# A change to a kernel

A Trainium2 kernel in Tile. Each change is traced through the code before it is run; then its result is given, and at the end why.

## The inputs

From the reference program:

~~~python
D_MODEL = 1024
BATCH = 1
SEQ = 512
DEPTH = 2
CTX_LEN = 256
GRID_W = 64
EPS = 1e-6
F_GROUPS = 4
F_GROUP_DIM = D_MODEL // 16
F_WIDTH = F_GROUPS * F_GROUP_DIM
M_HEADS = 4
M_HEAD_DIM = D_MODEL // 16
M_WIDTH = M_HEADS * M_HEAD_DIM
M_CONV_W = 3
M_CHUNK = 128
M_GATES = 2 * 2 * M_HEADS
A_HEADS = 8
A_NOPE = D_MODEL // 16
A_ROPE = D_MODEL // 32
A_V = D_MODEL // 16
A_WIDTH = A_HEADS * A_V
Q_LORA = 3 * D_MODEL // 8
KV_LORA = D_MODEL // 4
ROPE_BASE = 10000.0
Q_BLOCK = 128
D_MIX = F_WIDTH + M_WIDTH + A_WIDTH
IN_SIZES = (F_WIDTH, 2 * M_WIDTH, M_WIDTH, M_WIDTH, M_GATES, Q_LORA, KV_LORA, A_ROPE)
IN_COLS = sum(IN_SIZES)
N_EXPERTS = 16
EC_FACTOR = 2
EXPERT_FF = D_MODEL
kernel_name = "hybrid_fnet_mlstm_mla_ec_diffusion"
_drawn_inputs = setup_inputs
def setup_inputs(seed: int = 0) -> dict:
    key = jax.random.key(seed)
    ks = jax.random.split(key, 24)
    nrm = lambda k, shape, s: jax.random.normal(k, shape, jnp.float32) * s
    L, D = DEPTH, D_MODEL
    return {
        "x": nrm(ks[0], (BATCH, SEQ, D), 1.0),
        "c": nrm(ks[1], (BATCH, D), 1.0),
        "ctx": nrm(ks[2], (BATCH, CTX_LEN, D), 1.0),
        "c_ctx": nrm(ks[3], (D,), 1.0),
        "ada_w": nrm(ks[4], (L, D, 6 * D), 0.5 * D ** -0.5),
        "ada_b": nrm(ks[5], (L, 6 * D), 0.01),
        "norm1_g": 1.0 + nrm(ks[6], (L, D), 0.05),
        "norm2_g": 1.0 + nrm(ks[7], (L, D), 0.05),
        "w_in": nrm(ks[8], (L, D, IN_COLS), D ** -0.5),
        "m_conv_w": nrm(ks[9], (L, M_CONV_W, 2 * M_WIDTH), M_CONV_W ** -0.5),
        "m_conv_b": nrm(ks[10], (L, 2 * M_WIDTH), 0.01),
        "m_ib": nrm(ks[11], (L, 2, M_HEADS), 0.1),
        "m_fb": 3.0 + nrm(ks[12], (L, 2, M_HEADS), 0.5),
        "m_norm_g": 1.0 + nrm(ks[13], (L, M_WIDTH), 0.05),
        "a_qnorm_g": 1.0 + nrm(ks[14], (L, Q_LORA), 0.05),
        "a_wq_up": nrm(ks[15], (L, Q_LORA, A_HEADS * (A_NOPE + A_ROPE)), Q_LORA ** -0.5),
        "a_kvnorm_g": 1.0 + nrm(ks[16], (L, KV_LORA), 0.05),
        "a_wkv_up": nrm(ks[17], (L, KV_LORA, A_HEADS * (A_NOPE + A_V)), KV_LORA ** -0.5),
        "w_out": nrm(ks[18], (L, D_MIX, D), D_MIX ** -0.5),
        "router_w": nrm(ks[19], (L, D, N_EXPERTS), D ** -0.5),
        "e_w_gate": nrm(ks[20], (L, N_EXPERTS, D, EXPERT_FF), D ** -0.5),
        "e_w_up": nrm(ks[21], (L, N_EXPERTS, D, EXPERT_FF), D ** -0.5),
        "e_w_down": nrm(ks[22], (L, N_EXPERTS, EXPERT_FF, D), EXPERT_FF ** -0.5),
        "final_g": 1.0 + nrm(ks[23], (D,), 0.05),
    }
def setup_inputs(seed=0):
    import zlib
    import numpy as np
    out = dict(_drawn_inputs(seed))
    spreads = {}
    factors = {'ctx': 3.354,
     'ada_b': 5.25,
     'norm1_g': 4.107,
     'norm2_g': 3.535,
     'm_conv_b': 8.0,
     'm_ib': 8.0,
     'm_norm_g': 7.721,
     'a_qnorm_g': 8.0,
     'a_kvnorm_g': 8.0}
    for name, (base, spread) in spreads.items():
        noise = np.random.default_rng([zlib.crc32(name.encode()), seed]).standard_normal(out[name].shape)
        drawn = base * np.exp(spread * noise) if base else spread * noise
        out[name] = __import__('jax').numpy.asarray(drawn.astype(out[name].dtype))
    for name, factor in factors.items():
        out[name] = (out[name] * factor).astype(out[name].dtype)
    return out
~~~

## The kernel

This version passes the check below. Parts that the changes do not touch are left out, as marked.

~~~python
import math
from contextlib import ExitStack
import numpy as np
import concourse.bass as bass
import concourse.tile as tile
from concourse import mybir
F = mybir.dt.float32
R = mybir.dt.float32r
U32 = mybir.dt.uint32
AF = mybir.ActivationFunctionType
OP = mybir.AluOpType
AX = mybir.AxisListType
L = 2
D = 1024
TX = 512
TC = 256
T = TX + TC
NT = T // 128
KD = D // 128
NE = 16
CAPX = 64
CAPC = 32
CAP = CAPX + CAPC
SEGS = ((0, TX), (TX, TC))
# ... lines 25 to 27 left out
V_ADAB, V_N1, V_N2, V_CW, V_CB, V_QN, V_KVN, V_MN = 0, 48, 56, 64, 76, 80, 83, 85
# ... lines 29 to 32 left out
MT_MISC, MT_QK, MT_CKV, MT_CQ, MT_O = 0, 1, 5, 7, 10
NMT = 12
def _layout(a):
# ... lines 36 to 47 left out
    cols += list(range(qk0, qk0 + 512)) + list(range(ckv0, ckv0 + 256))
    cols += list(range(cq0, cq0 + 384)) + list(range(o0, o0 + 256))
    wt = w[:, :, cols].reshape(L, KD, 128, NMT // 2, 2, 128)
    o["win"] = wt.transpose(0, 3, 2, 4, 1, 5).reshape(L, NMT // 2, 128, 2048)
    cols = list(range(f0, f0 + 256)) + list(range(v0, v0 + 256))
    wt = w[:, :, cols].reshape(L, KD, 128, 2, 256)
    o["winfv"] = wt.transpose(0, 3, 2, 1, 4).reshape(L, 2, 128, 2048)
    wq = g["a_wq_up"].reshape(L, 3, 128, 8, 96)
    nope = list(range(64))
    rope = [64 + j for j in range(32)]
    rsw = [64 + (j + 16) % 32 for j in range(32)]
    ev = wq[:, :, :, 0::2][..., nope + rope + rsw]
    od = wq[:, :, :, 1::2][..., rope + rsw + nope]
    wq = np.stack([ev, od], 4)
    wq = wq.reshape(L, 3, 128, 2, 2, 2, 128)
    o["wq"] = wq.transpose(0, 3, 2, 4, 5, 1, 6).reshape(L, 2, 128, 1536)
    wkv = g["a_wkv_up"].reshape(L, 2, 128, 8, 128)
    wk = wkv[..., :64].reshape(L, 2, 128, 4, 128).transpose(0, 2, 3, 1, 4).reshape(L, 128, 1024)
    wv = wkv[..., 64:].transpose(0, 2, 1, 3, 4).reshape(L, 128, 1024)
    o["wkv"] = np.concatenate([wv, wk], 2)
    wo = g["w_out"].reshape(L, KD, 128, 4, 2, 128)
    o["wout"] = wo.transpose(0, 3, 2, 4, 1, 5).reshape(L, 4, 128, 2048)
    wr = g["router_w"].reshape(L, KD, 128, NE).transpose(2, 0, 1, 3)
    o["wr"] = wr.reshape(128, L * KD * NE)
    o["eg"], o["eu"], o["ed"] = g["e_w_gate"], g["e_w_up"], g["e_w_down"]
    v = np.zeros((128, NV), np.float32)
    for l in range(L):
        b = l * V_LAYER
        v[:, b + V_ADAB:b + V_ADAB + 48] = g["ada_b"][l].reshape(48, 128).T
        v[:, b + V_N1:b + V_N1 + 8] = g["norm1_g"][l].reshape(8, 128).T
        v[:, b + V_N2:b + V_N2 + 8] = g["norm2_g"][l].reshape(8, 128).T
        v[:, b + V_CW:b + V_CW + 12] = g["m_conv_w"][l].reshape(12, 128).T
        v[:, b + V_CB:b + V_CB + 4] = g["m_conv_b"][l].reshape(4, 128).T
        v[:, b + V_QN:b + V_QN + 3] = g["a_qnorm_g"][l].reshape(3, 128).T
        v[:, b + V_KVN:b + V_KVN + 2] = g["a_kvnorm_g"][l].reshape(2, 128).T
        v[:, b + V_MN:b + V_MN + 2] = g["m_norm_g"][l].reshape(2, 128).T
        for r in (0, 32):
            v[r:r + 8, b + V_IB] = g["m_ib"][l].reshape(8)
            v[r:r + 8, b + V_FB] = g["m_fb"][l].reshape(8)
    v[:, V_FG:V_FG + 8] = g["final_g"].reshape(8, 128).T
    v[:, V_C:V_C + 16:2] = g["c"][0].reshape(8, 128).T
    v[:, V_C + 1:V_C + 16:2] = g["c_ctx"].reshape(8, 128).T
    o["vec"] = v
    return {k: np.ascontiguousarray(a) for k, a in o.items()}
def _constants():
# ... lines 93 to 99 left out
    o["masks"] = m.transpose(1, 0, 2).reshape(128, 256)
# ... lines 101 to 103 left out
    sel = np.zeros((128, 8), f32)
# ... lines 105 to 120 left out
    rows = np.repeat(np.arange(8, dtype=f32), 64)
# ... lines 122 to 129 left out
    one = np.ones((64, T), f32)
# ... lines 131 to 152 left out
def mixed(g, works):
    works = list(works)
    while True:
# ... lines 156 to 162 left out
        if works:
            works.pop(0)()
        yield
def weave(a, b, rate):
# ... lines 167 to 169 left out
            next(g)
        except StopIteration:
            done[i] = True
    while not all(done):
        if not done[0]:
            step(0, a)
        due = rate + due if not done[0] else 1
        while due >= 1 and not done[1]:
            step(1, b)
            due -= 1
XB = 2
RATE = (0.6, 0.8)
# ... lines 182 to 187 stand in the diff
class _Filler:
    def __init__(self, f, layer, j, h):
        self.f, self.layer, self.j, self.h = f, layer, j, h
    def __call__(self):
        self.f(self.layer, self.j, self.h)
class _Kernel:
    def __init__(self, es, tc, io, out):
        self.es, self.tc, self.nc, self.io, self.out = es, tc, tc.nc, io, out
        self.nscr = 0
        nc = self.nc
        sb = self.sb = self.pool("sb", 1)
        self.ps = es.enter_context(tc.tile_pool(name="ps", bufs=2, space=bass.MemoryType.PSUM))
# ... lines 200 to 204 left out
        self.XT = {}
        self.vec = sb.tile([128, NV], F, name="vec")
        nc.sync.dma_start(self.vec, io["vec"])
        self.ident = sb.tile([128, 128], F, name="ident")
        nc.sync.dma_start(self.ident, io["ident"])
        self.sel = sb.tile([128, 664], F, name="sel")
        nc.sync.dma_start(self.sel, io["sel"])
        self.iota = sb.tile([128, 512], F, name="iota")
# ... lines 213 to 222 left out
        self.sq = []
    def pool(self, name, bufs, **kw):
        return self.es.enter_context(self.tc.tile_pool(name=name, bufs=bufs, **kw))
    def big(self):
        return self.ps.tile([128, 1024], F, name="big", tag="big", bufs=3)
    def small(self):
        return self.ps.tile([128, 512], F, name="sm", tag="sm", bufs=2)
    def mm(self, out, a, b, start, stop):
        self.nc.tensor.matmul(out, a, b, start=start, stop=stop)
# ... lines 232 to 234 left out
    def low(self, out, x, h, eng=None):
        (eng or self.nc.vector).tensor_tensor(out=out, in0=x, in1=h.bitcast(F), op=OP.subtract)
    def copy(self, out, x):
        self.nc.scalar.activation(out, x, AF.Copy)
    def vslice(self, l, off, n=1):
        b = l * V_LAYER + off
        return self.vec[:, b:b + n]
# ... lines 242 to 249 left out
        nc.scalar.activation(r, t, AF.Exp, scale=-0.5)
        self.newton(r, v, t)
    def log_sigmoid(self, out, x):
        nc = self.nc
        nc.scalar.activation(out, x, AF.Abs)
        nc.scalar.activation(out, out, AF.Exp, scale=-1.0)
        nc.scalar.activation(out, out, AF.Ln, bias=1.0)
        nc.vector.scalar_tensor_tensor(out, x, 0.0, out, op0=OP.min, op1=OP.subtract)
    def place(self, i, dt=F):
        return self.sb.tile([128, XB, T], dt, name=f"X{i}", tag=f"X{i}", bufs=1)
    def load_x(self, i, src, w=slice(0, T)):
# ... lines 261 to 264 left out
    def scratch(self):
        self.nscr += 1
        return self.ring.tile([128, 1024], R, name="scr", tag=("wH", "wL")[self.nscr % 2], bufs=2)[:, 0:T].bitcast(F)
    def slot(self, dt=F, name="s3"):
        return self.s3.tile([128, T], dt, name=name, tag="s3", bufs=self.nslot)
    def square(self, m, x, w):
        nc = self.nc
        sq = self.slot()
# ... lines 273 to 276 left out
        self.sq = s[0:1] + [sq]
    def rstd_cols(self, nt, dim):
        nc = self.nc
        ps = self.small()
        if self.sq:
# ... lines 282 to 287 left out
            sums = ps[:, 0:2 * nt:2]
        else:
            row = self.sb.tile([128, 128], F, name="row", tag="arow", bufs=2)
            self.copy(row, self.sums[:, 0:128])
            self.tr(ps[:, 0:128], row)
            sums = ps[:, 0:128:32]
# ... lines 294 to 298 left out
    def sum_rows(self, x, w, nt, first, last, scratch):
        sq = scratch()
        self.nc.scalar.activation(sq[:, w], x[:, w], AF.Square)
        self.add_rows(sq, w, nt, first, last)
    def add_rows(self, sq, w, nt, first, last):
        n = 32 * nt
        for g in range(4):
            lo, hi = max(w.start, g * n), min(w.stop, g * n + n)
            if lo < hi:
                self.mm(self.sums[32 * g:32 * g + 32, lo - g * n:hi - g * n], self.ones[:, 0:32], sq[:, lo:hi], first and lo == g * n, last and hi == g * n + n)
# ... lines 309 to 322 left out
    def halves(self, x, w, name="hl"):
        h, lo = self.slot(R, name + "H"), self.slot(R, name + "L")
# ... lines 325 to 327 left out
    def piece(self, src):
        raw = self.arr[:, self.narr % 4, 0:src.shape[1]]
# ... lines 330 to 332 left out
    def split(self, raw, eng=None, pool=None):
        n = raw.shape[1]
        h, lo = ((pool or self.ring).tile([128, 1024], R, name=t, tag=t, bufs=2) for t in ("wH", "wL"))
# ... lines 336 to 339 left out
        for _ in range(n):
            if self.fillers:
                self.fillers.pop(0)()
    def mm3(self, ps, w, h, segs, ks, last=None):
        (wh, wl), (hh, hl) = w, h
        last = ks[-1] if last is None else last
        for i in range(len(ks) + LATE):
            if i < len(ks):
                k = ks[i]
                for a, n in segs:
                    self.mm(ps[:, a:a + n], wh(k), hh(k, a, n), k == 0, False)
                    self.mm(ps[:, a:a + n], wh(k), hl(k, a, n), False, False)
            if i >= LATE:
                k = ks[i - LATE]
                for a, n in segs:
                    self.mm(ps[:, a:a + n], wl(k), hh(k, a, n), False, k == last)
# ... lines 356 to 360 left out
        nc.scalar.activation(cs, c, AF.Exp, scale=-1.0)
# ... lines 362 to 364 left out
    def ada(self, l, j, h, pool=None):
        nc = self.nc
        self.ada_end()
        src = self.io["ada"][l, j, h]
        if pool:
            raw = pool.tile([128, 2048], F, name="raw", tag="raw", bufs=4)
            nc.sync.dma_start(raw, src)
            raw = [raw[:, 0:1024], raw[:, 1024:2048]]
        else:
            raw = [self.piece(src[:, i * 1024:(i + 1) * 1024]) for i in range(2)]
        ps = self.small()
# ... lines 376 to 384 left out
    def ada_end(self):
# ... lines 386 to 390 left out
        bias = self.vslice(l, V_ADAB + 4 * j, 4).unsqueeze(2).to_broadcast([128, 4, 2])
# ... lines 392 to 394 left out
    def md(self, l, b, s):
        return self.mod[l][b // 4][:, b % 4, s:s + 1]
# ... lines 397 to 402 left out
    def attention(self, l):
        nc, io, tc = self.nc, self.io, self.tc
        ctxout = l < L - 1
        segs = SEGS if ctxout else SEGS[:1]
        hi = T if ctxout else TX
        nt = NT if ctxout else 4
        w = slice(0, hi)
        full = slice(0, T)
        with ExitStack() as es:
            P = lambda name, bufs=1, **kw: es.enter_context(tc.tile_pool(name=f"{name}{l}", bufs=bufs, **kw))
# ... lines 413 to 433 left out
            def scale(i):
                for k in range(i * XB, i * XB + XB):
                    t1[k] = self.slot(name="t1")
                    for s, (a, n) in enumerate(SEGS):
                        nc.vector.scalar_tensor_tensor(t1[k][:, a:a + n], self.XT[k][:, a:a + n], self.md(l, 8 + k, s), r[:, a:a + n], op0=OP.mult, op1=OP.mult)
            def norm(i):
                ks = range(i * XB, i * XB + XB)
                for k in ks:
                    hH.append(self.slot(R, "hH"))
                    for s, (a, n) in enumerate(SEGS):
                        nc.scalar.activation(hH[k][:, a:a + n], t1[k][:, a:a + n], AF.Identity, bias=self.md(l, k, s))
                x = self.place(i, R)
                for k in ks:
                    hL.append(x[:, k - ks[0]])
                    for s, (a, n) in enumerate(SEGS):
                        nc.vector.scalar_tensor_tensor(hL[k][:, a:a + n], t1[k][:, a:a + n], self.md(l, k, s), hH[k][:, a:a + n].bitcast(F), op0=OP.add, op1=OP.subtract)
            hh = (lambda k, a, n: hH[k][:, a:a + n], lambda k, a, n: hL[k][:, a:a + n])
            def weights(mt):
                raw = self.piece(io["win"][l, mt // 2][:, 1024 * (mt % 2):1024 * (mt % 2) + 1024])
                return [(lambda x: lambda k: x[:, k * 128:(k + 1) * 128])(x) for x in self.split(raw, nc.gpsimd)]
            def group(mt, sg):
                ws = weights(mt)
                self.fill()
                ps = self.big()
                self.mm3(ps, ws, hh, sg, list(range(KD)))
                return ps
            begun = {}
            def begin():
                for mt in (MT_MISC, MT_QK):
                    begun[mt] = self.big(), weights(mt)
            with tc.tile_pool(name=f"ada{l}", bufs=1, side="right") as ap:
                def product(mt, i):
                    ps, ws = begun[mt]
                    self.mm3(ps, ws, hh, SEGS, range(i * XB, i * XB + XB), KD - 1)
                if l == 0:
                    for h in range(2):
                        self.ada(0, 2, h, ap)
                    self.ada_end()
                    scale(0)
                    scale(1)
                    self.ada(0, 0, 0, ap)
                    begin()
                    self.ada(0, 0, 1, ap)
                    self.ada_end()
                    norm(0)
                    for h in range(2):
                        self.ada(0, 3, h, ap)
                    product(MT_MISC, 0)
                    self.ada_end()
                    norm(1)
                    scale(2)
                    scale(3)
                    self.ada(0, 1, 0, ap)
                    product(MT_QK, 0)
                    product(MT_MISC, 1)
                    self.ada(0, 1, 1, ap)
                    product(MT_QK, 1)
                    self.ada_end()
                    late = (2, 3)
                else:
                    begin()
                    late = range(KD // XB)
                for i in late:
                    if l > 0:
                        scale(i)
                    norm(i)
                    product(MT_MISC, i)
                    product(MT_QK, i)
            esr = ExitStack()
            mp = esr.enter_context(tc.tile_pool(name=f"mp{l}", bufs=1, side="right"))
            masks = mp.tile([128, 2, 128], F, name="masks")
            nc.sync.dma_start(masks.rearrange("p a b -> p (a b)"), io["masks"])
            if l == 0:
                nc.sync.dma_start(self.iota, io["iota"])
            ps = begun[MT_MISC][0]
            gi, gf = self.slot(name="gi"), self.slot(name="gf")
            for dst, q in ((gi, 0), (gf, 32)):
                nc.gpsimd.memset(dst[0:40, :], 0.0)
                src = ps[q:q + 8, :]
                nc.vector.tensor_copy(dst[0:8, 0:TC], src[:, TX:T])
                nc.vector.tensor_copy(dst[0:8, TC:T], src[:, 0:TX])
                nc.vector.tensor_copy(dst[32:40, :], src[:, 0:T][:, ::-1])
            krr = self.slot(name="krr")
            self.copy(krr[64:128, :], ps[64:128, 0:T])
            qk = []
            for m in range(4):
                ps = begun[MT_QK][0] if m == 0 else group(MT_QK + m, SEGS)
                cv = self.slot(name="cv")
                tap = lambda j: self.vslice(l, V_CW + 4 * j + m)
                nc.scalar.activation(cv, ps[:, 0:T], AF.Identity, scale=tap(1), bias=self.vslice(l, V_CB + m))
                for a, n in SEGS:
                    nc.vector.scalar_tensor_tensor(cv[:, a + 1:a + n], ps[:, a:a + n - 1], tap(0), cv[:, a + 1:a + n], op0=OP.mult, op1=OP.add)
                    nc.vector.scalar_tensor_tensor(cv[:, a:a + n - 1], ps[:, a + 1:a + n], tap(2), cv[:, a:a + n - 1], op0=OP.mult, op1=OP.add)
                ex = self.slot(name="ex")
                self.log_sigmoid(ex, cv)
                nc.scalar.activation(ex, ex, AF.Exp)
                nc.vector.scalar_tensor_tensor(ex, cv, 0.125 if m >= 2 else 1.0, ex, op0=OP.mult, op1=OP.mult)
                qk.append(ex)
            def tokmajor(j, nts, put):
                parts = [self.split(self.piece(io["winfv"][l, j][:, 1024 * i:1024 * i + 1024]), None if i else nc.gpsimd) for i in range(2)]
                for t in range(nts):
                    ps = self.small()[:, 0:256]
                    sl = slice(t * 128, (t + 1) * 128)
                    for k in range(KD):
                        wh, wl = parts[k // 4]
                        c = slice(k % 4 * 256, k % 4 * 256 + 256)
                        self.mm(ps, hH[k][:, sl], wh[:, c], k == 0, False)
                        self.mm(ps, hH[k][:, sl], wl[:, c], False, False)
                        self.mm(ps, hL[k][:, sl], wh[:, c], False, k == KD - 1)
                    put(t, ps)
                    yield
            va = mp.tile([128, NT, 4, 65], F, name="va")
            nc.gpsimd.memset(va, 1.0)
            y = [None] * 8
            def rest():
                def ckv(m):
                    ps = group(MT_CKV + m, SEGS)
                    ckvT.append(self.slot(name="ckvT"))
                    self.copy(ckvT[m], ps[:, 0:T])
                def cq(m):
                    ps = group(MT_CQ + m, segs)
                    cqT.append(self.slot(name="cqT"))
                    self.copy(cqT[m][:, w], ps[:, w])
                def gate(m):
                    ps = group(MT_O + m, segs)
                    self.log_sigmoid(so[m][:, w], ps[:, w])
                    nc.scalar.activation(so[m][:, w], so[m][:, w], AF.Exp)
# ... lines 561 to 591 left out
            P = lambda name: self.em.enter_context(tc.tile_pool(name=f"{name}{l}", bufs=1, side="right"))
# ... lines 593 to 601 left out
    def out_proj(self, l, y, segs, loaded, done):
        hl = [lambda k, a, n, i=i: y[k][i][:, a:a + n] for i in range(2)]
        for m in range(KD):
            raw = self.piece(self.io["wout"][l, m // 2][:, m % 2 * 1024:m % 2 * 1024 + 1024])
            ws = [(lambda x: lambda k: x[:, k * 128:(k + 1) * 128])(x) for x in self.split(raw, self.nc.gpsimd)]
# ... lines 607 to 614 left out
    def mlstm_rows(self, l, mp, gi, gf):
# ... lines 616 to 627 left out
        M = rw("M")
# ... lines 629 to 639 left out
        def put(dst, q, src, scale=None):
# ... lines 641 to 653 left out
        last = ch(M)[:, :, 127:128].to_broadcast([40, NT, 128])
# ... lines 655 to 669 left out
        ps = self.small()
# ... lines 671 to 683 left out
    def mlstm(self, l, mp, qk, va, masks, nt):
        nc = self.nc
        ast, GT, Md = self.ast, self.GT, self.Md
        order = ((4, 5, 0, 1, 2, 3), (5, 4, 3, 2, 1, 0))
# ... lines 688 to 750 left out
    def mlstm_end(self, l, mp, so, y, nt, w):
        nc, hs = self.nc, self.hs
        ss = mp.tile([128, 3, NT * 4], F, name="ss")
        for t in range(nt):
            sq = mp.tile([128, 4, 64], F, name="sq", tag="kw", bufs=3)
# ... lines 756 to 769 left out
    def fourier(self, l, fH, fL, y, segs, mid):
        nc, io = self.nc, self.io
        raw = self.piece(io["ch"])
        cH, cL = (x.rearrange("p (s b c) -> p s b c", s=2, b=3) for x in self.halves(raw, slice(0, T), "ch"))
        y[0], y[1] = [self.slot(name="ya") for _ in range(2)]
        for s, (a, n) in enumerate(segs):
            step = s + 1
            half = n // 2
            t0, nk = a // 128, n // 128
# ... lines 779 to 801 left out
            for c, (pH, pL) in enumerate(hv):
                for v in range(2):
# ... lines 804 to 808 left out
                    if v == 0:
                        src, lo, hi = ps[:, 0:half + 1], a, a + half + 1
                    else:
                        src, lo, hi = ps[:, half - 1:0:-1], a + half + 1, a + n
# ... lines 813 to 816 left out
    def latents(self, l, src, off, w, dim):
        sq = [self.slot(name="sq") for _ in src]
# ... lines 819 to 821 left out
        self.sums = self.small()
# ... lines 823 to 832 left out
    def rotary_keys(self, krr):
# ... lines 834 to 837 left out
        ps = self.big()
# ... lines 839 to 841 left out
        for r in (slice(64, 128), slice(0, 64)):
            h, lo = self.slot(R, "kh"), self.slot(R, "kl")
# ... lines 844 to 864 left out
    def mla(self, l, y, segs, w, nt, home):
        nc, io, tc = self.nc, self.io, self.tc
        scale = 96.0 ** -0.5
        nq, nkv, kr = self.lat
        with tc.tile_pool(name=f"ma{l}", bufs=1, side="right") as wp:
# ... lines 870 to 877 left out
            def prep(hd):
# ... lines 879 to 893 left out
                at = lambda x: (lambda k: x[:, (3 * h + k) * 128:(3 * h + k + 1) * 128])
# ... lines 895 to 900 left out
            def scores(hd, blk, i):
                (kh, kl), q = ready[hd]
                k0, ksegs = keys(blk)
# ... lines 904 to 917 left out
            def turn(hd, blk, i, pr):
                k0, _ = keys(blk)
# ... lines 920 to 930 left out
            def values(hd, blk):
                k0, _ = keys(blk)
# ... lines 933 to 966 left out
    def route_begin(self, l, segs):
# ... lines 968 to 970 left out
        ws = self.slot(name="ws")[:, 0:256].rearrange("p (k s e) -> p k s e", k=KD, s=2)
# ... lines 972 to 979 left out
        for s in range(len(segs)):
# ... lines 981 to 983 left out
            self.lsh.append(mo.tile([128, NE], F, name=f"lsh{s}"))
# ... lines 985 to 997 left out
    def route_end(self, l, segs):
        nc, mo = self.nc, self.mo
        ctxout = len(segs) > 1
        nt = (segs[-1][0] + segs[-1][1]) // 128
# ... lines 1002 to 1005 left out
        ps = self.small()
# ... lines 1007 to 1026 left out
        ps = self.small()
# ... lines 1028 to 1052 left out
        mv = mo.tile([NE, 4, CAPX], F, name="mv")
        nc.vector.tensor_copy(mv[:, 0, :], val[32:48, :][:, ::-1])
        nc.vector.tensor_scalar(mv[:, 1, :], fx[32:48, :][:, ::-1], 256.0, None, op0=OP.add)
        nc.vector.tensor_tensor(out=mv[:, 2, :], in0=val[0:16, :], in1=mv[:, 0, :], op=OP.is_ge)
        nc.vector.tensor_tensor(out=mv[:, 3, :], in0=fx[0:16, :], in1=mv[:, 1, :], op=OP.subtract)
        nc.vector.tensor_tensor(out=mv[:, 3, :], in0=mv[:, 3, :], in1=mv[:, 2, :], op=OP.mult)
        nc.vector.tensor_tensor(out=fx[0:16, :], in0=mv[:, 3, :], in1=mv[:, 1, :], op=OP.add)
        nc.vector.tensor_tensor(out=val[0:16, :], in0=val[0:16, :], in1=mv[:, 0, :], op=OP.max)
        ps = self.small()
        self.tr(ps[0:64, 0:96], val)
        self.tr(ps[0:64, 96:192], fx)
        gw = mo.tile([128, 3, NE], F, name="gw")
        gx = mo.tile([CAP, NE], U32, name="gx")
        ix = mo.tile([128, NE // 2], F, name="ix")
        ic = mo.tile([128, NE // 4], F, name="ic")
        nc.vector.tensor_copy(gx[0:64, :], ps[0:64, 96:112])
        if ctxout:
            nc.vector.tensor_scalar(gx[64:96, :], ps[0:32, 160:176], float(TX), None, op0=OP.add)
        for q in range(2):
            nc.vector.tensor_copy(ix[64 * q:64 * q + 64, :], ps[0:64, 96 + q:112:2])
        if ctxout:
            for q in range(4):
                nc.vector.tensor_copy(ic[32 * q:32 * q + 32, :], ps[0:32, 160 + q:176:4])
        for q in range(4):
            for b, src in enumerate((ps[0:32, 0:16], ps[32:64, 0:16], ps[0:32, 64:80])[:3 if ctxout else 2]):
                self.copy(gw[32 * q:32 * q + 32, b, :], src)
        self.routed = gw, gx, ix, ic
    def prefetch(self, l):
        i = self.npre
        self.npre += 1
        wn, e, k, c = self.plan[i]
        n = c.stop - c.start
        nk = 2048 // n
        s = i % NRAW
        if s in RING:
            raws = [self.ring.tile([128, 1024], F, name=t, tag=t, bufs=2) for t in ("wH", "wL")]
        elif s in ARR:
            j = 2 * (s - ARR[0])
            raws = [self.arr[:, j:j + 2].rearrange("p a b -> p (a b)")]
        else:
            pool = self.er if s < 4 else self.ring2
            raws = [pool.tile([128, 2048], F, name="raw", tag="raw", bufs=4 if s < 4 else NRAW - 8)]
        per = nk // len(raws)
        blocks = []
        for j, raw in enumerate(raws):
            if NPRE <= i < NRAW:
                self.nc.gpsimd.tensor_copy(raw[0:1, 0:1], self.rows0[0:1, 0:1])
            k0 = k + j * per
            v = raw.rearrange("p (k n) -> p k n", k=per)
            self.nc.sync.dma_start(v, self.io[wn][l, e, k0 * 128:(k0 + per) * 128, c].rearrange("(k p) n -> p k n", p=128))
            blocks += [v[:, i] for i in range(per)]
        self.raws.append(blocks)
    def moe(self, l):
        nc, io, tc = self.nc, self.io, self.tc
        ctxout = l < L - 1
        segs = SEGS if ctxout else SEGS[:1]
        cap = CAP if ctxout else CAPX
        nb = cap // 32
        w = slice(0, T if ctxout else TX)
        nt = NT if ctxout else 4
        hd = self.hd
        gw, gx, ix, ic = self.routed
        with ExitStack() as es:
            P = lambda name, **kw: es.enter_context(tc.tile_pool(name=f"{name}{l}", bufs=1, **kw))
            self.ring2 = P("ring2")
            ep = P("ep")
            pend = []
            def gather(e):
                xe = ep.tile([CAP, D], F, name="xe", tag="xe", bufs=2)
                nc.gpsimd.indirect_dma_start(out=xe[0:cap, :], out_offset=None, in_=hd[:, :], in_offset=bass.IndirectOffsetOnAxis(ap=gx[0:cap, e:e + 1], axis=0))
                return xe
            def turnx(src):
                x = ep.tile([128, KD, CAP], F, name="x", tag="x", bufs=2)
                for i in range(2):
                    ps = self.small()
                    for k in range(4):
                        c = (4 * i + k) * 128
                        self.tr(ps[:, k * 128:k * 128 + cap], src[0:cap, c:c + 128])
                    ks = slice(4 * i, 4 * i + 4)
                    pv = ps.rearrange("p (k c) -> p k c", c=128)[:, :, 0:cap]
                    nc.vector.tensor_tensor(out=x[:, ks, 0:cap], in0=pv, in1=shift[:, ks, 0:cap], op=OP.add)
                return lambda k, b: x[:, k, 32 * b:32 * b + 32]
            def turnh(sg):
                h = ep.tile([128, 3, 2, 128], F, name="h", tag="h", bufs=2)
                hf = h.rearrange("p b j c -> p (b j) c")
                per = 3 if nb == 3 else 4
                for i in range(0, 2 * nb, per):
                    ps = self.small()
                    for k in range(per):
                        self.tr(ps[:, k * 128:(k + 1) * 128], sg[:, (i + k) * 128:(i + k + 1) * 128])
                    self.copy(hf[:, i:i + per], ps[:, 0:per * 128].rearrange("p (k c) -> p k c", c=128))
                return lambda k, b: h[:, b, k % 2, 32 * (k // 2):32 * (k // 2) + 32]
            def product(x, mid=None, rate=None):
                ps = self.big()
                for k in range(KD):
                    if k % 2 == 0:
                        raw = self.raws.pop(0)
                    for b in range(nb):
                        for q in range(4):
                            self.mm(ps[32 * q:32 * q + 32, 256 * b:256 * b + 256], x(k, b), raw[k % 2][:, 256 * q:256 * q + 256],
                                    k == 0 and b % 2 == 0, k == KD - 1 and b in (1, nb - 1))
                    if k % 2 == 1 and self.npre < len(self.plan):
                        self.prefetch(l)
                    if rate and k in rate:
                        for f in pend[:2]:
                            f()
                        del pend[:2]
                    if k == KD - 4 and mid:
                        mid()
                return ps
            def hidden(pg, pu, last):
                sg = ep.tile([128, 768], F, name="sg", tag="sg", bufs=2)[:, 0:256 * nb]
                silu = nc.scalar.activation(sg, pg[:, 0:256 * nb], AF.Silu)
                if last:
                    with tc.issue_after(silu.ins):
# ... lines 1168 to 1184 stand in the diff
                for s, b0, n, per in kinds:
                    if e % per == 0:
                        yt[s] = [ep.tile([128, D], R, name=f"y{s}", tag=f"y{s}{i}", bufs=2 if s == 0 else 1) for i in range(2)]
            def weigh(e, ps):
                rows(e)
                n = 256 * nb
                yf = ep.tile([128, 768], F, name="yf", tag="yf", bufs=1)[:, 0:n]
                qs = [ep.tile([128, 768], R, name="yq", tag=f"yq{i}", bufs=1)[:, 0:n] for i in range(2)]
                v = lambda x: x.rearrange("p (b c) -> p b c", c=256)
                nc.vector.tensor_tensor(out=v(yf), in0=v(ps[:, 0:n]), in1=gw[:, 0:nb, e:e + 1].to_broadcast([128, nb, 256]), op=OP.mult)
                self.copy(qs[0], yf)
                self.low(qs[1], yf, qs[0])
                for s, b0, k, per in kinds:
                    for b in range(b0, b0 + k):
                        o = 32 * k * (e % per) + 32 * (b - b0)
                        for q in range(4):
# ... lines 1201 to 1254 stand in the diff
                self.prefetch(l)
            nx = {}
            def nextx(e):
                if e < NE:
                    nx["x"] = turnx(xe.pop(e))
                    if e + 1 < NE:
                        xe[e + 1] = gather(e + 1)
            def nexth(sg):
# ... lines 1263 to 1268 stand in the diff
                x = nx["x"]
                pg = product(x, lambda: nexth(sg), before)
# ... lines 1271 to 1277 stand in the diff
    def finish(self):
        nc, tc = self.nc, self.tc
        w = slice(0, TX)
        with tc.tile_pool(name="fin", bufs=1) as fp:
            for k in range(KD):
                x, g = self.XT[k][:, w], self.vec[:, V_FG + k:V_FG + k + 1]
                if k < KD - 2:
                    nc.gpsimd.tensor_scalar(x, x, g, 1.0, op0=OP.mult, op1=OP.mult)
                else:
                    nc.scalar.activation(x, x, AF.Copy, scale=g)
            rc = self.rstd_cols(TX // 128, D)
            for t in range(TX // 128):
                ps = self.big()
                sl = slice(t * 128, (t + 1) * 128)
                for k in range(KD):
                    self.tr(ps[:, k * 128:(k + 1) * 128], self.XT[k][:, sl])
                y = fp.tile([128, D], F, name="y", tag="y", bufs=4)
                for i in range(2):
                    c = slice(512 * i, 512 * i + 512)
                    if i == 0:
                        nc.scalar.activation(y[:, c], ps[:, c], AF.Copy, scale=rc[:, t:t + 1])
                    else:
                        nc.vector.tensor_scalar(y[:, c], ps[:, c], rc[:, t:t + 1], None, op0=OP.mult)
                    nc.sync.dma_start(self.out[sl, c], y[:, c])
    def build(self):
        order = [("eg", 0)] + [x for e in range(NE - 2) for x in (("eu", e), ("eg", e + 1), ("ed", e))]
        order += [("eu", NE - 2), ("eg", NE - 1), ("eu", NE - 1), ("ed", NE - 2)]
        self.plan = [(n, e, k, slice(0, D)) for n, e in order for k in range(0, KD, 2)]
        self.plan += [("ed", NE - 1, k, c) for c in HALVES for k in range(0, KD, 4)]
        self.raws, self.ring2 = [], None
        for l in range(L):
            with ExitStack() as self.em:
                self.attention(l)
                self.moe(l)
        self.finish()
def kernel(**inputs):
    import concourse.bacc as bacc
    from concourse.bass_utils import run_bass_kernel_spmd
    arrays = {**_layout(inputs), **_constants()}
    nc = bacc.Bacc("TRN2", target_bir_lowering=False, num_devices=1)
    io = {k: nc.dram_tensor(f"in_{k}", a.shape, F, kind="ExternalInput").ap() for k, a in arrays.items()}
    out = nc.dram_tensor("out_y", (TX, D), F, kind="ExternalOutput").ap()
    with tile.TileContext(nc) as tc:
        with ExitStack() as es:
            _Kernel(es, tc, io, out).build()
    r = run_bass_kernel_spmd(nc, [{f"in_{k}": a for k, a in arrays.items()}], core_ids=[0])
    return np.ascontiguousarray(np.asarray(r.results[0]["out_y"]).reshape(1, TX, D))
~~~

## The check

Each version is built for the chip and then run in the instruction-level simulator with its race detector on. The run must end, and the outputs must be finite and agree with the reference within bounds. A version can fail by a data race, a semaphore race, a deadlock, NaN or inf, wrong values, a read of memory that it has not written, or a refusal by the build. The simulator fills memory that was never written with NaN and refuses most reads of bytes that still belong to an earlier tile. Tile gives a tile its slot at its first write; tiles of one tag take their slots in the order in which the code first writes them, while other ready work may be reordered; a deadlock over slots is found when the kernel is built.

## Change 1, to the kernel above

~~~diff
--- before.py
+++ after.py
@@ -182,6 +182,7 @@
 LATE = 3
 LAG = 5
 HALVES = (slice(0, 512), slice(512, 1024))
+LAST = NE - 2
 NRAW = 12
 NPRE = 8
 ARR, RING = (4, 5), (6, 7)
@@ -1168,17 +1169,15 @@
                         nc.scalar.preload_act_table_set(ACTS)
                 nc.vector.tensor_tensor(out=sg, in0=sg, in1=pu[:, 0:256 * nb], op=OP.mult)
                 return sg
-            def scatter(s, y, sel, m, last=False):
+            def scatter(s, y, sel, m):
                 a, n = SEGS[s]
-                ps = (self.big() if last else self.small())[:, 0:n]
+                p = sel.shape[0]
+                ps = self.small()[:, 0:n]
                 c = slice(m * 128, (m + 1) * 128)
-                self.mm(ps, y[0][:, c], sel, True, False)
-                self.mm(ps, y[1][:, c], sel, False, True)
+                self.mm(ps, y[0][0:p, c], sel, True, False)
+                self.mm(ps, y[1][0:p, c], sel, False, True)
                 x = self.XT[m][:, a:a + n]
                 nc.vector.scalar_tensor_tensor(x, ps, self.md(l, 40 + m, s), x, op0=OP.mult, op1=OP.add)
-                if last:
-                    scratch = lambda: self.er.tile([128, 2048], F, name="sq", tag="raw", bufs=4)[:, 0:T]
-                    self.sum_rows(self.XT[m], slice(a, a + n), nt, m == 0, m == KD - 1, scratch)
             yt = [None, None]
             kinds = ((0, 0, 2, 2), (1, 2, 1, 4))[:len(segs)]
             def rows(e):
@@ -1201,54 +1200,120 @@
                             i, d = (slice(32 * q, 32 * q + 32), slice(256 * b, 256 * b + 256)), (slice(o, o + 32), slice(256 * q, 256 * q + 256))
                             self.copy(yt[s][0][d], qs[0][i].bitcast(F))
                             nc.vector.tensor_copy(yt[s][1][d], qs[1][i].bitcast(F))
-            def onehot(e, s, per):
-                n = SEGS[s][1]
-                oh = ep.tile([128, 512], R, name="oh", tag="oh", bufs=2)[:, 0:n]
-                nc.vector.tensor_scalar(oh, self.iota[:, 0:n], (ix, ic)[s][:, e // per:e // per + 1], None, op0=OP.is_equal)
-                return oh
             def collect(e, ps):
                 weigh(e, ps)
-                for s, _, _, per in kinds:
-                    if e % per == per - 1:
-                        sel, y = onehot(e, s, per), yt[s]
-                        pend.extend([lambda m=m, s=s, y=y, sel=sel: scatter(s, y, sel, m) for m in range(KD)])
+                for s, _, k, per in kinds:
+                    if e % per == per - 1 or e == LAST - 1:
+                        n, p = SEGS[s][1], 32 * k * (e % per + 1)
+                        sel = ep.tile([128, 512], R, name="oh", tag="oh", bufs=2)[0:p, 0:n]
+                        nc.vector.tensor_scalar(sel, self.iota[0:p, 0:n], (ix, ic)[s][0:p, e // per:e // per + 1], None, op0=OP.is_equal)
+                        pend.extend([lambda m=m, s=s, y=yt[s], sel=sel: scatter(s, y, sel, m) for m in range(KD)])
+            tiles = lambda: self.er.tile([128, 2048], R, name="yl", tag="raw", bufs=4)
+            slots, marks, parts = {}, {}, {}
+            def last_slots():
+                for e in range(LAST, NE):
+                    slots[e] = ep.tile([128, 3], F, name=f"slots{e}")
+                    o, c = 64 * (e % 2), 32 * (e % 4)
+                    for q in range(4):
+                        for b, src in enumerate((ix[o:o + 32, e // 2:e // 2 + 1], ix[o + 32:o + 64, e // 2:e // 2 + 1], ic[c:c + 32, e // 4:e // 4 + 1])[:nb]):
+                            self.copy(slots[e][32 * q:32 * q + 32, b:b + 1], src)
+            def last_marks():
+                for e in range(LAST, NE):
+                    t = tiles()
+                    marks[e] = [t[:, 512 * b:512 * b + n] for b, n in enumerate((TX, TX, TC)[:nb])]
+                    for b, o in enumerate(marks[e]):
+                        nc.vector.tensor_scalar(o, self.iota[:, 0:o.shape[1]], slots[e][:, b:b + 1], None, op0=OP.is_equal)
+            def gated(e, ps, n, at=0):
+                if e not in parts:
+                    t = tiles()
+                    parts[e] = t[:, 0:768], t[:, 768:1536]
+                h, lo = (x[:, at:at + n * nb] for x in parts[e])
+                yf = ep.tile([128, 768], F, name="yf", tag="yf", bufs=1)[:, 0:n * nb]
+                v = lambda x: x.rearrange("p (b c) -> p b c", c=n)
+                nc.vector.tensor_tensor(out=v(yf), in0=v(ps[:, 0:n * nb]), in1=gw[:, 0:nb, e:e + 1].to_broadcast([128, nb, n]), op=OP.mult)
+                self.copy(h, yf)
+                self.low(lo, yf, h)
+            def terms(ps, ms, bs):
+                todo = []
+                for b in bs:
+                    for i in range(2):
+                        for m in sorted(ms, key=lambda m: m % 2):
+                            q, o = m // 2, 256 * b + 128 * (m % 2)
+                            todo.append((m, q, LAST, b, parts[LAST][i][:, o:o + 128]))
+                for b in bs:
+                    for i in range(2):
+                        for m in ms:
+                            q, o = m % 4, 128 * nb * (m // 4) + 128 * b
+                            todo.append((m, q, NE - 1, b, parts[NE - 1][i][:, o:o + 128]))
+                left = {m: len(todo) // len(ms) for m in ms}
+                opened = set()
+                for m, q, e, b, y in todo:
+                    r = slice(32 * q, 32 * q + 32)
+                    left[m] -= 1
+                    self.mm(ps[m], y[r, :], marks[e][b][r, :], m not in opened, left[m] == 0)
+                    opened.add(m)
+            places = [0]
+            def scratch():
+                places[0] += 1
+                if places[0] % 2:
+                    return ep.tile([128, KD, CAP], F, name="x", tag="x", bufs=2).rearrange("p a b -> p (a b)")
+                return ep.tile([128, 768], F, name="sg", tag="sg", bufs=2)
+            def add(s, m, ps, sums):
+                a, n = SEGS[s]
+                w = slice(a, a + n)
+                x = self.XT[m]
+                nc.vector.scalar_tensor_tensor(x[:, w], ps, self.md(l, 40 + m, s), x[:, w], op0=OP.mult, op1=OP.add)
+                sq = scratch()
+                if s == 0:
+                    nc.scalar.activation(sq[:, w], x[:, w], AF.Square)
+                else:
+                    nc.gpsimd.tensor_tensor(out=sq[:, w], in0=x[:, w], in1=x[:, w], op=OP.mult)
+                sums.append(lambda: self.add_rows(sq, w, nt, m == 0, m == KD - 1))
             def collect_last(x):
-                e = NE - 1
-                rows(e)
-                at = ((0, 64), (1, 96), (2, 0))[:nb]
-                ps = self.big()
-                sel = []
-                def half(i):
-                    c = HALVES[i]
-                    for s, g, o in ((0, slice(64, 128), slice(64, 128)), (1, slice(0, 32), slice(96, 128)))[:len(segs)]:
-                        h, lo = yt[s]
-                        nc.scalar.activation(h[o, c], ps[g, c], AF.Copy, scale=gl[g, :])
-                        nc.vector.scalar_tensor_tensor(lo[o, c], ps[g, c], gl[g, :], h[o, c].bitcast(F), op0=OP.mult, op1=OP.subtract)
-                def out(ms):
-                    for m in ms:
-                        for s in range(len(segs)):
-                            scatter(s, yt[s], sel[s], m, True)
-                for i in range(2):
-                    for k in range(KD):
+                e, sums = NE - 1, []
+                def some(i, ps, ks):
+                    for k in ks:
                         if k % 4 == 0:
-                            raw = self.raws.pop(0)
-                        for b, p in at:
-                            self.mm(ps[p:p + 32, HALVES[i]], x(k, b), raw[k % 4], k == 0, k == KD - 1)
-                        if i == 1 and k == 3:
-                            out(range(0, 2))
-                    half(i)
-                    if i == 0:
-                        self.sums = self.small()
-                        sel = [onehot(e, s, per) for s, _, _, per in kinds]
-                out(range(2, KD))
+                            raws[i, k // 4] = self.raws.pop(0)
+                        raw = raws[i, k // 4][k % 4]
+                        for b in range(nb):
+                            for q in range(4):
+                                self.mm(ps[32 * q:32 * q + 32, 128 * b:128 * b + 128], x(k, b), raw[:, 128 * q:128 * q + 128], k == b == 0, k == KD - 1 and b == nb - 1)
+                def latent(i):
+                    ps = [self.big() for _ in range(2)]
+                    at = {4 * i + q: ps[q // 2][:, 512 * (q % 2):512 * (q % 2) + 512] for q in range(4)}
+                    terms(at, list(at), (0, 1))
+                    for m in at:
+                        add(0, m, at[m], sums)
+                def context(i):
+                    for p in range(2 if ctxout else 0):
+                        ps = self.big()
+                        at = {4 * i + 2 * p + q: ps[:, 512 * q:512 * q + TC] for q in range(2)}
+                        terms(at, list(at), (2,))
+                        for m in at:
+                            add(1, m, at[m], sums)
+                def flush():
+                    while sums:
+                        sums.pop(0)()
+                raws = {}
+                ps = [self.small(), self.small()]
+                some(0, ps[0], range(KD))
+                gated(e, ps[0], 128)
+                some(1, ps[1], range(0, KD // 2))
+                self.sums = self.small()
+                latent(0)
+                some(1, ps[1], range(KD // 2, KD))
+                gated(e, ps[1], 128, 128 * nb)
+                context(0)
+                flush()
+                latent(1)
+                context(1)
+                flush()
             self.rows0 = gather(0)
             shift = ep.tile([128, KD, CAP], F, name="shift")
             for s, c in enumerate((slice(0, CAPX), slice(CAPX, CAP))[:len(segs)]):
                 for p in range(KD // 4):
                     nc.vector.tensor_copy(shift[:, 4 * p:4 * p + 4, c], self.mod[l][6 + p][:, :, s:s + 1].to_broadcast([128, 4, c.stop - c.start]))
-            gl = ep.tile([128, 1], F, name="gl")
-            for b, p in ((0, 64), (1, 96), (2, 0))[:nb]:
-                nc.vector.tensor_copy(gl[p:p + 32, :], gw[p:p + 32, b, NE - 1:NE])
             x = turnx(self.rows0)
             xe = {1: gather(1)}
             while self.npre < NRAW:
@@ -1263,6 +1328,7 @@
                 nx["h"] = turnh(sg)
             after, before = range(4, 8), range(0, 4)
             pg = product(x)
+            last_slots()
             for e in range(NE - 1):
                 pu = product(x, lambda: nextx(e + 1), after)
                 sg = hidden(pg, pu, False)
@@ -1271,7 +1337,8 @@
                 h = nx["h"]
                 if e == NE - 2:
                     sg = hidden(pg, product(x), True)
-                    collect(e, product(h, lambda: nexth(sg)))
+                    last_marks()
+                    gated(e, product(h, lambda: nexth(sg)), 256)
                 else:
                     collect(e, product(h))
             collect_last(nx["h"])
~~~

### Trace

1. Hunks in order.
- `LAST = NE - 2` = 14.
- `scatter` loses `last`; contracts over `0:p` rows; always `small()`.
- `onehot` and old `collect` replaced: scatter also at `e == LAST - 1` with `p = 32*k*(e % per + 1)`. New `slots` (ep), `marks` and `parts` (pool `er`, tag `raw`, dtype R, bufs=4), `gated`, `terms`, `scratch` (tags `x`, `sg`), `add`. `collect_last` rewritten: two `small()` products, `self.sums = small()`, `big()` tiles in `latent` and `context`. `gl` removed.
- `last_slots()` after the first product.
- At e=14: `last_marks()`, then `gated(14, ..., 256)` replaces `collect`.

2. Partial scatter at e=13. s=0: per=2, k=2, p=128, as before. s=1: per=4, k=1, 13%4=1, p=64. `weigh` wrote `yt[1]` rows 0:32 (e=12) and 32:64 (e=13); `y[0][0:p, c]` reads only those. `ic[0:64, 3]` holds experts 12 and 13, from `ps[0:32, 160+q:176:4]`. The drain of `pend`: after `collect(13)` it holds up to 16 entries; `pu` of e=14 (`after`) and `pg` (`before`) each run 2 entries at 4 values of k, 16 in all. Empty before `collect_last`.

3. `slots`. Expert 14: o=0, `ix[0:32,7]`, `ix[32:64,7]`; c=64, `ic[64:96,3]`. Expert 15: o=64, c=96. Column 7 of `ix` rows 64q holds expert 14+q; column 3 of `ic` rows 32q holds expert 12+q. Both match. With nb=2 the `ic` slice is dropped by `[:nb]` and `ic` is never read. Starts are all multiples of 32.

4. `marks`: columns 0:512, 512:1024, 1024:1280 of a 2048-wide tile, each written on all 128 partitions before `terms` reads it; widths equal the PSUM outputs (512 and TC).

5. Slots of tag `raw` in `er` (bufs=4). The plan has 47×4+4 = 192 items; s = i%12, `er` for s<4. A product pops pieces and prefetches 12 ahead. Last items: eu14 172–175, eg15 176–179, eu15 180–183, ed14 184–187, ed15 188–191. Items 180–183 have s=0..3 and are the last `er` users; 184–187 sit in ARR and RING, 188–191 in `ring2`. `last_marks` comes after `product(x)` of eu15, which frees all four. New tiles: marks14, marks15, parts14, parts15, exactly four, all live to the end. The old `scratch` on this tag is gone, so no fifth is needed inside `moe`. A later layer's prefetch comes after `terms` in code order.

6. Layouts. For expert 14, `ps[32q.., 256b..]` holds block b at D columns 256q..256q+256, so m=2q+(m%2), offset `256*b + 128*(m%2)`, q=m//2. It matches. For expert 15, half i gives column block m=4i+q at `128*nb*i + 128*b`; `q = m % 4` and `128*nb*(m//4)` match, at most 768. `gw` is replicated over the four quadrants. `latent(0)` and `context(0)` read only half 0 of parts15, written by the first `gated`.

7. Flags in `some`: `k == b == 0` starts each quadrant q once, clearing its bank quadrant; b=1,2 find clear bits and overwrite in disjoint columns. The Trainium skill, "PSUM — Partial Sum Buffer", gives this as a working idiom. All lhsT start at partition 0, and the four outputs are column tiles.

8. `small()` slots (bufs=2). ps[0] first written in `some(0)`, released after `gated`; ps[1] first written next; `sums` first written at the first `flush()`, by which time ps[0] and ps[1] are both read. No cycle.

9. `big()` slots (bufs=3): `latent(0)` two, `context(0)` two more; each waits only on vector reads in `add` of an earlier tile. The product of ed14 is released by `gated`.

10. Scratch slots. Does a `sq` write wait on an `add_rows` that sits behind a matmul that waits on it? Layer 0, up to the first flush: 4 latent plus 4 context adds make 8 `sq` tiles on tags `x` and `sg`, 2 slots each, so 4 slots. Tiles 5–8 are written by GpSimd and wait for `add_rows` of tiles 1–4. Those `add_rows` need only the squares of `latent(0)` and the `sums` slot. The `context` matmuls need big slots freed by the vector op in `gated` or `add`, not by the square. GpSimd stalls alone and the tensor work proceeds. The squares of tiles 1–4 on the scalar queue precede the `copy` of the second `gated`; they need tags `x` and `sg` free: `x` of expert 15 is done after eu15, `sg` after `turnh` in the ed14 product. No cycle. `sq[:, w]` up to 768 fits both shapes (8×96 and 768).

11. `add_rows` flags. nt=6, n=192. Order: m=0..3 s=0, then m=0..3 s=1. Group g=2 covers 384:576: s=0 starts it (lo=384), s=1 part has lo=512, no start, columns 128:192, overwritten on clear bits. g=3 starts at s=1, m=0 in its own quadrant. Stops come at m=7: g=2 at s=1 (hi=576). Each start precedes the other writes in its quadrant.

12. Row tiles in `terms`. Operands `y[r, :]`, `marks[e][b][r, :]` have K=32 at partition 32q, so each q is a different row tile, writing all 128 partitions of `ps[m]`. Each m has its own bank (512 fp32 offsets of a big tile). But bank m gets row tile m//2 from expert 14 and m%4 from expert 15.
- `latent(0)`: first loop order m=0,2,1,3, row tiles 0,1,0,1; second loop m=0,1,2,3, row tiles 0,1,2,3. Bank m=1 takes row tile 0 then row tile 1; bank m=3 takes row tile 1 (last matmul of loop one), then row tile 3 four matmuls later.
- `context`, p=1: m=2,3, q=1,1 twice, then q=2,3: bank m=2 takes row tile 1, and two matmuls later row tile 2.

13. Is anything ordering these? The Trainium skill, "PSUM — Partial Sum Buffer", states that different row tiles cannot access one bank at once and that software must synchronise them; the Trainium skill, "TensorE: Matmul & The Clock Gate", says row-tiled matmuls run concurrently a few ns apart. Tile gives two TensorE instructions queue order only. No printed line adds a semaphore or manual dependency. In `latent(0)`, the last row-tile-1 write to bank m=3 is followed by row tile 0 (m=0), row tile 1 (m=1), which must queue behind it in the same tile, then row tiles 2 and 3; in-order start would then separate them in time. In `context` p=1, the sequence m=2(rt1), m=3(rt1), m=2(rt2) is likewise separated by a same-tile matmul, which explains the `sorted` key. In `latent(1)`: loop one ends m=4(2),6(3),5(2),7(3); then m=4(0), m=5(1). m=5 at row tile 1 follows m=5 at row tile 2 with only rt3 and rt0 between, neither sharing a tile, so both writes to bank m=5 can be in flight together.

14. Build checks come earlier. lhsT and rhs both start at partition 32q, output at 0: consistent tile position. Both operands are R, written by engines. Space growth is two 3-column tiles less `gl`. Nothing printed points to a refusal.

15. Weighing. Values, slots and reads close. The open fault is the unsynchronised pair of row tiles on one PSUM bank in `terms`, present on every run, sharpest at m=5 in `latent(1)`. The forecast is a PSUM bank conflict reported as a data race.

Verdict before the run: it fails with a data race (chance of passing: 35 in 100).

### Result

The version failed with a data race.

~~~text
PsumBankConflict: PSUM bank conflict (core 0): PE WRITE(big_11962) and the earlier PE WRITE(big_11962) both use PSUM bank 7, partitions 0-31, and nothing orders them: the earlier instruction is PE instruction #8176 and engine PE is only synchronized with PE instructions through #8113. PSUM collision: two Tensor Engine matmuls from different row tiles (stationary operands at SBUF partitions 0 and 32, tiling mode 32x128) write the same PSUM bank quadrant (partitions 0-127 and 0-127) without ordering. The PE array runs different row tiles of one tiling mode concurrently; on trn2 this is NRT error 1004 (PSUM_COLLISION) at 4 or more fp32 columns per matmul and silently wrong sums at 1-2 columns.
Prior Instruction I-11978 :  PE Matmult out=[dt.float32@big_11962_set+512:[[1024, 128], [1, 512]]] in=[dt.float32r@yl_11689_set+512:[[2048, 32], [1, 512]], dt.float32r@yl_11805_set+1152:[[2048, 32], [1, 128]]] start_tensor_calc=False stop_tensor_calc=False tile_size=(32, 128) tile_position=(0, 0) 
Current Instruction I-11981 :  PE Matmult out=[dt.float32@big_11962_set+512:[[1024, 128], [1, 512]]] in=[dt.float32r@yl_11693_set+65536:[[2048, 32], [1, 512]], dt.float32r@yl_11908_set+65536:[[2048, 32], [1, 128]]] start_tensor_calc=False stop_tensor_calc=False tile_size=(32, 128) tile_position=(32, 0) 
~~~

## Trying a fix

Step 12 found it: bank `m=1` in `latent(0)`. I-11978 reads `yl_11805` at 768+384, expert 14's low part, row tile 0; I-11981 reads `yl_11908` at 65536=32*2048, expert 15, row tile 1. Both experts need row tile `m % 4`; `product` can lay expert 14 out so.

~~~diff
--- before.py
+++ after.py
@@ -1144,5 +1144,6 @@
                     self.copy(hf[:, i:i + per], ps[:, 0:per * 128].rearrange("p (k c) -> p k c", c=128))
                 return lambda k, b: h[:, b, k % 2, 32 * (k // 2):32 * (k // 2) + 32]
-            def product(x, mid=None, rate=None):
+            def product(x, mid=None, rate=None, apart=False):
+                n = 128 if apart else 256
                 ps = self.big()
                 for k in range(KD):
@@ -1151,6 +1152,8 @@
                     for b in range(nb):
                         for q in range(4):
-                            self.mm(ps[32 * q:32 * q + 32, 256 * b:256 * b + 256], x(k, b), raw[k % 2][:, 256 * q:256 * q + 256],
-                                    k == 0 and b % 2 == 0, k == KD - 1 and b in (1, nb - 1))
+                            for i in range(256 // n):
+                                o, c = 256 * b + n * i, 512 * i + n * q
+                                self.mm(ps[32 * q:32 * q + 32, o:o + n], x(k, b), raw[k % 2][:, c:c + n],
+                                        k == 0 and b % 2 == 0 and i == 0, k == KD - 1 and b in (1, nb - 1) and o % 256 + n == 256)
                     if k % 2 == 1 and self.npre < len(self.plan):
                         self.prefetch(l)
@@ -1239,5 +1242,5 @@
                     for i in range(2):
                         for m in sorted(ms, key=lambda m: m % 2):
-                            q, o = m // 2, 256 * b + 128 * (m % 2)
+                            q, o = m % 4, 256 * b + 128 * (m // 4)
                             todo.append((m, q, LAST, b, parts[LAST][i][:, o:o + 128]))
                 for b in bs:
@@ -1339,5 +1342,5 @@
                     sg = hidden(pg, product(x), True)
                     last_marks()
-                    gated(e, product(h, lambda: nexth(sg)), 256)
+                    gated(e, product(h, lambda: nexth(sg), apart=True), 256)
                 else:
                     collect(e, product(h))
~~~

With `apart`, quadrant q of expert 14 holds column blocks q and 4+q, so every matmul into bank m, in `latent` and `context`, comes from row tile `m % 4`. Each group is opened once per bank and quadrant; the second 128 columns find clear bits and overwrite. Slots and space stay as they were. The remaining risk is a second fault after the first `latent(0)`, which the stopped run never reached. Chance of passing: 84 in 100.

The patched version passed the check.

The run confirms the patch cures the fault: the matmuls into each bank m now share row tile `m % 4`, with no ordering added. It was not run on a chip. "Both experts need row tile `m % 4`" says too much: with no ordering added and all these matmuls in one tiling mode, what is needed is one common row tile per bank, and `m // 2` would also serve if expert 15's product were laid out for it. The patch gives up expert 14's single 256-column matmul per block and quadrant of the down product for two of 128. The four blocks of `latent` now have four different row tiles, so `sorted` is no longer needed to put different row tiles next to each other.

## Why change 1 failed

The rule comes from the message and agrees with the skill page on PSUM cited in step 13: matmuls from different row tiles of one tiling mode may not write one bank quadrant without synchronisation, and queue order is not that. In the kernel before the change, `scatter` contracted over all 128 rows, so one row tile wrote each bank that it used.

On a chip, overlapping writes of this kind, 512 columns wide here, raise error 1004. Whether this exact pair overlaps in time on a chip was not run, so harm there is possible but not shown.

The trace in hindsight. Step 12 decided it: "Bank m=1 takes row tile 0 then row tile 1" is the reported pair. The verdict and its cause were right.

Step 13 cleared bank m=3 of `latent(0)` with "in-order start would then separate them in time", and cleared `context` p=1 as "likewise separated by a same-tile matmul"; it never weighed the m=1 pair that step 12 had listed. The checker gave no such credit: the reported pair has m=3 (row tile 1) and m=0 (row tile 0) between, and was still flagged. The first report is in `latent(0)`, ahead of the m=5 in `latent(1)` that step 15 stressed.

That m=5 pair is the same fault, not reached by the failing run; in the patched version both of its writes come from row tile 1. "Which explains the `sorted` key" is false: in `context` p=1 the key leaves the order m=2, 3 as it was, and it reorders only the four blocks of `latent`. Step 9's "each waits only on vector reads in `add`" is false for the two tiles of `latent(0)`: no `add` of that layer comes before them, and the `big()` tiles before them are read in `hidden`, where the scalar engine reads `pg`, and in `gated`. The result did not turn on it. The result settles step 14: the build accepted the kernel.

To carry over. When matmuls with operands sliced at partitions 32q write one PSUM bank, list the row tile of every write per bank and quadrant. More than one row tile of one tiling mode in one bank quadrant with only queue order between them is a conflict, and the two matmuls between the reported pair did not order it for the checker.
